# A change to a kernel

A Trainium2 kernel in Tile for eight cores. Each change is traced through the code before it is run; then its result is given, and at the end why.

## The inputs

From the reference program:

~~~python
D_MODEL = 2048
BATCH = 1
SEQ = 256
DEPTH = 2
N_MIXERS = 2
PLE_DIM = 256
D_FF = ((8 * D_MODEL // 3 + 255) // 256) * 256
EPS = 1e-6
GM_WIDTH = D_MODEL
GM_CHUNK = 128
GM_HEAD_DIM = 128
GM_HEADS = GM_WIDTH // GM_HEAD_DIM
S5_WIDTH = D_MODEL
S5_GROUP = 16
S5_GROUPS = S5_WIDTH // S5_GROUP
S5_STATE = 64
DT_MIN = 1e-3
DT_MAX = 1e-1
N_A = (DEPTH + 1) // 2
N_B = DEPTH // 2
kernel_name = "hybrid_gmlp_s5_interleaved_trunk"
~~~

The reference program's inputs, by name, type and shape, before any split over the cores:

~~~text
x: bfloat16 [1, 256, 2048]
p: bfloat16 [2, 1, 256, 256]
norm_mix: bfloat16 [2, 2048]
norm_ffn: bfloat16 [2, 2048]
norm_ple: bfloat16 [2, 2048]
norm_final: bfloat16 [2048]
gm_w_in: bfloat16 [1, 2048, 4096]
gm_ln_g: bfloat16 [1, 2048]
gm_ln_b: bfloat16 [1, 2048]
gm_w_s: bfloat16 [1, 16, 128, 128]
gm_b_s: bfloat16 [1, 16, 128]
gm_w_out: bfloat16 [1, 2048, 2048]
s5_w_in: bfloat16 [1, 2048, 2048]
s5_a_re: bfloat16 [1, 128, 64]
s5_a_im: bfloat16 [1, 128, 64]
s5_log_dt: bfloat16 [1, 128]
s5_b_re: bfloat16 [1, 128, 64, 16]
s5_b_im: bfloat16 [1, 128, 64, 16]
s5_c_re: bfloat16 [1, 128, 16, 64]
s5_c_im: bfloat16 [1, 128, 16, 64]
s5_d: bfloat16 [1, 2048]
s5_w_out: bfloat16 [1, 2048, 4096]
ffn_w1: bfloat16 [2, 2048, 5632]
ffn_w3: bfloat16 [2, 2048, 5632]
ffn_w2: bfloat16 [2, 5632, 2048]
ple_w_gate: bfloat16 [2, 2048, 2048]
ple_w_proj: bfloat16 [2, 256, 2048]
~~~

## The kernel

This version passes the check below. Parts that the changes do not touch are left out, as marked.

~~~python
import math
import concourse.bass as bass
import concourse.tile as tile
from concourse import mybir
BF = mybir.dt.bfloat16
F32 = mybir.dt.float32
HF = mybir.dt.float16
AF = mybir.ActivationFunctionType
OP = mybir.AluOpType
AX = mybir.AxisListType
C8 = ("core_a", "core_b", "hbm")
# ... lines 12 to 18 stand in the diff
UP = 32.0
S_X = (2.0 ** -8, 2.0 ** -12, 2.0 ** -7, 2.0 ** -9, 2.0 ** -13)
GROUPS = [list(range(8))]
def input_shard_spec():
    return {
        "norm_ffn": (None, C8),
        "norm_ple": (None, C8),
        "norm_final": (C8,),
        "gm_ln_g": (None, C8),
        "gm_ln_b": (None, C8),
        "gm_w_s": (None, C8, None, None),
        "gm_b_s": (None, C8, None),
        "gm_w_out": (None, None, C8),
        "s5_w_in": (None, None, C8),
        "s5_a_re": (None, C8, None),
        "s5_a_im": (None, C8, None),
        "s5_log_dt": (None, C8),
        "s5_b_re": (None, C8, None, None),
        "s5_b_im": (None, C8, None, None),
        "s5_c_re": (None, C8, None, None),
        "s5_c_im": (None, C8, None, None),
        "s5_d": (None, C8),
        "ffn_w1": (None, None, C8),
        "ffn_w3": (None, None, C8),
        "ffn_w2": (None, C8, None),
        "ple_w_gate": (None, None, C8),
        "ple_w_proj": (None, None, C8),
    }
class K:
    def __init__(self, tc, ins, out):
        self.tc, self.nc, self.ins, self.out = tc, tc.nc, ins, out
# ... lines 50 to 56 stand in the diff
            n *= s
        acc, prev = n, None
        for q, m in reversed(self.wd):
            acc += m
# ... lines 61 to 67 stand in the diff
                reason="weight pacing")
        self.wd.append((d, n))
        return d
    def mm(self, ps, pairs, start=True, stop=True):
        n = len(pairs)
        for i, (l, r) in enumerate(pairs):
            self.nc.tensor.matmul(ps, l, r, start=start and i == 0, stop=stop and i == n - 1)
    def ts(self, out, in0, s1, op0, s2=None, op1=None, eng=None, **kw):
        e = eng or self.nc.vector
        if op1 is None:
# ... lines 78 to 88 left out
class Plan:
    def __init__(self):
        self.steps, self.by = [], {}
    def add(self, label, fn, pe=0.0, after=(), at=0.0, prio=0):
        assert label not in self.by, label
        st = dict(label=label, fn=fn, pe=pe, after=list(after), at=at, prio=prio, n=len(self.steps))
        self.steps.append(st)
        self.by[label] = st
    def order(self):
        done, todo, free, out = {}, list(self.steps), 0.0, []
        while todo:
            best = None
            for st in todo:
                if any(x not in done for x, _ in st["after"]):
                    continue
                r = max([st["at"]] + [done[x] + d for x, d in st["after"]])
                t = max(r, free) if st["pe"] else r
                key = (t, st["prio"], st["n"])
                if best is None or key < best[0]:
# ... lines 108 to 110 left out
            if st["pe"]:
                free = done[st["label"]]
            out.append((key[0], st))
            todo.remove(st)
        return out
def bc(ap, shape):
    return ap.to_broadcast(list(shape))
def kernel(tc, ins, outs):
    k = K(tc, ins, outs[0])
    PS = bass.MemoryType.PSUM
# ... lines 121 to 140 stand in the diff
    VRc = cst.tile([40, 128], BF, name="VRc")
    LDr = cst.tile([40, 2], BF, name="LDr")
    V.memset(VRc[:], 0.0)
    A.dma_start(out=VRa[:], in_=nm[0].rearrange("(r c) -> r c", c=128))
    A.dma_start(out=VRb[10:12, :], in_=ins["gm_ln_g"][:].rearrange("l (r c) -> (l r) c", c=128))
    A.dma_start(out=VRb[12:14, :], in_=ins["gm_ln_b"][:].rearrange("l (r c) -> (l r) c", c=128))
    A.dma_start(out=VRb[2:6, :], in_=ins["norm_ffn"][:].rearrange("l (r c) -> (l r) c", c=128))
    A.dma_start(out=VRb[6:10, :], in_=ins["norm_ple"][:].rearrange("l (r c) -> (l r) c", c=128))
    gmv = wts.tile([128, 16, 256], BF, name="gmv", tag="w8", bufs=4)
# ... lines 150 to 202 stand in the diff
        for i in range(5):
            w = wts.tile([128, D], BF, name=f"w2_{l}{i}", tag=f"w2_{i}")
            k.wload(w[:], v[128 * i:128 * i + 128, :])
# ... lines 206 to 227 stand in the diff
                    base=0, channel_multiplier=1)
    idb = cst.tile([128, 128], BF, name="idb")
    V.tensor_copy(out=idb[:], in_=idf[:])
    idh = cst.tile([128, 128], HF, name="idh")
    V.tensor_copy(out=idh[:], in_=idf[:])
    oneb = cst.tile([128, 128], BF, name="oneb")
    V.memset(oneb[:], 1.0)
    mhalf = cst.tile([128, 1], F32, name="mhalf")
    V.memset(mhalf[:], -0.5)
    UZ = [actp.tile([128, 2, 4, 4, 32], HF, name=f"uz{h}") for h in range(2)]
    for h in range(2):
        G.memset(UZ[h][:], 0.0)
    VT = cst.tile([128, 16], F32, name="VT")
    VB = cst.tile([128, 14], F32, name="VB")
    VC = cst.tile([128, 40], F32, name="VC")
    VU = cst.tile([128, 8], F32, name="VU")
# ... lines 244 to 247 left out
    def prep_vt():
        ps = psm.tile([128, 16], BF, name=f"p_{k.lbl}", tag="sm")
        T.transpose(ps[:], VRa[:], idb[0:16, 0:16])
        V.tensor_copy(out=VT[:], in_=ps[:])
    def prep_vb():
        ps = psm.tile([128, 14], BF, name=f"p_{k.lbl}", tag="sm")
        T.transpose(ps[:], VRb[:], idb[0:14, 0:14])
# ... lines 255 to 258 left out
    def prep_vc():
        V.tensor_copy(out=VRc[32:40, :].rearrange("r (g p) -> r g p", g=2),
                      in_=bc(LDr[32:40, :].unsqueeze(2), [8, 2, 64]))
        ps = psm.tile([128, 40], BF, name=f"p_{k.lbl}", tag="sm")
        T.transpose(ps[:], VRc[:], idb[0:40, 0:40])
        V.tensor_copy(out=VC[:], in_=ps[:])
    AGT = [[actp.tile([128, 8 * 258], HF, name=f"agb{h}{i}") for i in range(2)] for h in range(2)]
# ... lines 266 to 268 left out
    STB = [[actp.tile([128, 8, 1], F32, name=f"stb{h}{i}") for i in range(5)] for h in range(2)]
    LNB = [actp.tile([128, 8, 2], F32, name=f"lnb{h}") for h in range(2)]
    shared = [t[:] for h in range(2) for t in AGT[h] + [LNB[h]] + STB[h]]
    nsem = 2 * (1 + 7 + 4 + 5 + 1)
    with tc.collective(replica_groups=GROUPS, shared_outs=shared, sems=nsem) as cc:
        sems = list(cc.sems)
        def ag(dst, src, pat="R p a b -> S p R a b", kind="repeat"):
            r = sems.pop(0)
            inc = cc.remote_dma_broadcast_einops(dst, src, remote_sem=r, **{kind: pat})
            cc.wait_inc(r, inc, acquire=[dst])
        hT = [actp.tile([128, 16, 128], HF, name=f"hT{h}", tag=f"hT{h}") for h in range(2)]
# ... lines 280 to 283 left out
        vt, ut = [None, None], [None, None]
        WcT = cst.tile([128, 2, 128], BF, name="WcT")
        Tb = cst.tile([128, 2, 128], F32, name="Tb")
        pT = cst.tile([128, 2, 2, 256], BF, name="pT")
        pp0, pp1, ppg = [None, None], [None, None], [None, None]
        def kslice(buf, i):
            return buf[:, i // 2, i % 2, :]
        def acttile(h):
            return actp.tile([128, 2, 128], F32, name="xr", tag=f"xr{h}", bufs=2)
        def xgtile(h):
            return actp.tile([128, 2, 128], HF, name="xg", tag=f"xg{h}", bufs=2)
        def f1(name):
            return tmp.tile([128, 2, 128], F32, name=name, tag="k1", bufs=7)
        def trans(h, b):
            ps = pf.tile([128, 8, 128], BF, name=f"p_{k.lbl}", tag="f")
            for i in range(8):
                T.transpose(ps[:, i, :], xin[h][:, (8 * b + i) * 128:(8 * b + i + 1) * 128], idb[:])
            k.tt(hT[h][:, 8 * b:8 * b + 8, :], ps[:],
                 bc(VT[:, 8 * b:8 * b + 8].unsqueeze(2), [128, 8, 128]), OP.mult)
        def stat0(h):
            ss = tmp.tile([128, 1], F32, name="ss")
            k.act(AGT[h][1][:, 0:D].bitcast(BF), xin[h][:], AF.Square, accum_out=ss[:])
            k.ts(ss[:], ss[:], 1.0 / D, OP.mult, EPS, OP.add)
            rr = tmp.tile([128, 1], F32, name="rr0")
            k.tt(rr[:], ss[:], mhalf[:], OP.pow, eng=G)
            r0[h] = rr
        def bcast(rr, h):
            ps = psm.tile([128, 128], F32, name=f"p_{k.lbl}", tag="sm")
            T.matmul(ps[:], bc(rr[:], [128, 128]), idf[:], start=True, stop=True)
            rb = tmp.tile([128, 128], F32, name=f"rb{h}")
# ... lines 314 to 317 left out
        def res0(h):
            ps = psm.tile([128, 2, 128], BF, name=f"p_{k.lbl}", tag="sm")
            for j in range(2):
                T.transpose(ps[:, j, :], xown[:, h, 128 * j:128 * j + 128], idb[:])
            xres[h] = acttile(h)
            A.copy(out=xres[h][:], in_=ps[:])
            mk_xpg(h, g_ffn[0])
        def mk_xpg(h, g):
            xpg[h] = tmp.tile([128, 2, 128], F32, name="xpg", tag=f"xpg{h}", bufs=1)
# ... lines 327 to 333 stand in the diff
            sq = tmp.tile([128, 256], F32, name="vsq", tag="k1", bufs=7)
            k.act(v_[:], ps[:], AF.Gelu_apprx_tanh, scale=r0[h][:], accum_out=st[:, 0:1])
            k.act(sq[:], v_[:], AF.Square, accum_out=st[:, 1:2])
            pay = actp.tile([128, 2], F32, name=f"vpay{h}")
            k.ts(pay[:], st[:], 1.0 / D, OP.mult)
# ... lines 339 to 345 stand in the diff
            k.tt(u_[:], ps[:], bc(rb0[h][:].unsqueeze(1), [128, 2, 128]), OP.mult)
            k.act(u_[:], u_[:], AF.Gelu_apprx_tanh)
            ut[h] = u_
        def prep_ws():
            bss = f1("bss")
            k.ts(bss[:], bsb[:], S_UV, OP.mult)
            ps = psm.tile([128, 2, 128], BF, name=f"p_{k.lbl}", tag="sm")
            for j in range(2):
                T.transpose(ps[:, j, :], wsr[:, j, :], idb[:])
# ... lines 355 to 358 left out
        def prep_ws2(bss):
            ps2 = psm.tile([128, 2, 128], F32, name=f"p_{k.lbl}", tag="sm")
# ... lines 361 to 364 left out
        def gm_ln(h):
            ms = tmp.tile([128, 2], F32, name=f"d_{k.lbl}", tag="ms")
            V.tensor_reduce(out=ms[:], in_=LNB[h][:].rearrange("p r c -> p c r"), axis=AX.X, op=OP.add)
            m2 = tmp.tile([128, 1], F32, name="m2")
            k.tt(m2[:], ms[:, 0:1], ms[:, 0:1], OP.mult)
            va = tmp.tile([128, 1], F32, name="va")
            k.stt(va[:], ms[:, 1:2], EPS, m2[:], OP.add, OP.subtract)
            rs = tmp.tile([128, 1], F32, name="rs")
            k.tt(rs[:], va[:], mhalf[:], OP.pow, eng=G)
            vn = tmp.tile([128, 256], HF, name="vn")
            k.ts(vn[:], vt[h][:], ms[:, 0:1], OP.subtract, rs[:], OP.mult)
            vn_[h] = vn
        def gm_mix(h):
            vn = vn_[h]
            ps = psm.tile([128, 2, 128], F32, name=f"p_{k.lbl}", tag="sm")
# ... lines 380 to 388 left out
        def sq_res(h):
            XSQ[h] = tmp.tile([128, 2, 128], BF, name="xsq")
            k.act(XSQ[h][:], xres[h][:], AF.Square)
        def send_stats(h, si):
            ps = psm.tile([128, 1], F32, name=f"p_{k.lbl}", tag="sm")
            k.mm(ps[:], [(XSQ[h][:, j, :], oneb[:, 0:1]) for j in range(2)])
            pay = actp.tile([128, 1], F32, name=f"stp{h}{si}")
            k.ts(pay[:], ps[:], S_X[si] ** 2 / D, OP.mult, EPS / 8 * S_X[si] ** 2, OP.add)
            ag(STB[h][si][:], pay[:], "R p c -> S p R c")
        RR = {}
        def recv_rr(h, si):
            ms = tmp.tile([128, 1], F32, name=f"d_{k.lbl}", tag="msr")
            V.tensor_reduce(out=ms[:], in_=STB[h][si][:].rearrange("p r c -> p c r"), axis=AX.X, op=OP.add)
            rr = tmp.tile([128, 1], F32, name="rrr")
            k.tt(rr[:], ms[:], mhalf[:], OP.pow, eng=G)
            RR[h, si] = rr
# ... lines 405 to 411 stand in the diff
            for j in range(2):
                k.stt(xg[:, j, :], ps[:, j, :], gu_ffn[0][:, j:j + 1], xpg[h][:, j, :], OP.mult, OP.add)
            ag(AGB[h][1], xg[:])
            xn = acttile(h)
            k.stt(xn[:], ps[:], UP, xres[h][:], OP.mult, OP.add)
            xres[h] = xn
            sq_res(h)
            mk_xpg(h, g_ple[0])
        ffb, fps = {}, {}
        def ffn_tiles(l, b):
# ... lines 422 to 431 stand in the diff
                    w = W13[l][kk // 4]
                    T.matmul(ent[0][:, slot, :], w[:, kk % 4, c:c + 128], kslice(buf, kk),
                             start=ent[1], stop=kk == 15, skip_group_check=True)
                    ent[1] = False
        def ffn_act(l, h, b, si):
            ps = fps[l, h, b][0]
            rb = RB[h, si]
            if b == 0:
                ffb[h] = actp.tile([128, 6, 128], HF, name="ff", tag=f"ff{h}")
# ... lines 441 to 450 left out
            regs = [(slice(0, 128), slice(0, n))] + ([(slice(0, 64), slice(1, 2))] if b == 2 else [])
# ... lines 452 to 458 left out
        def ffn_out(l, h, b, abuf):
            j, rs = b // 2, range(4 * (b % 2), 4 * (b % 2) + 4)
            if b == 0:
                asrc[l, h] = actp.tile([128, 2, 8, 128], HF, name="as", tag=f"hT{h}")
            src = asrc[l, h]
            ps = pf.tile([128, 4, 128], F32, name=f"p_{k.lbl}", tag="f")
            first = True
            for kk in range(6):
                for i, r in enumerate(rs):
                    c = 128 * (2 * r + j)
                    T.matmul(ps[:, i, :], W2[l][kk][:, c:c + 128], ffb[h][:, kk, :],
                             start=first, stop=kk == 5, skip_group_check=True)
                    first = False
            dst = src[:, j, rs[0]:rs[0] + 4]
            if b % 2 == 0:
                A.copy(out=dst, in_=ps[:])
            else:
                V.tensor_copy(out=dst, in_=ps[:])
                ag(abuf[:, j], src[:, j], "R p S t -> S p R t", kind="rearrange")
        T3 = {}
        def ffn_red(l, h, j, abuf, gbuf, gnext):
            av = abuf[:, j]
            t1 = tmp.tile([128, 4, 128], HF, name=f"d_{k.lbl}", tag="k1", bufs=7)
            t2 = tmp.tile([128, 2, 128], HF, name="t2", tag="k1", bufs=7)
# ... lines 483 to 489 left out
            if j == 1:
# ... lines 491 to 495 left out
                if gnext is not None:
                    mk_xpg(h, gnext)
        def prep_pT(l):
            ps = psm.tile([128, 2, 256], BF, name=f"p_{k.lbl}", tag="sm")
            for kt in range(2):
                for h in range(2):
                    T.transpose(ps[:, kt, 128 * h:128 * h + 128], praw[:, l, h, 128 * kt:128 * kt + 128], idb[:])
            A.copy(out=pT[:, l], in_=ps[:])
        def prep_pp0(h):
            ps = psm.tile([128, 2, 128], F32, name=f"p_{k.lbl}", tag="sm")
            for j in range(2):
                k.mm(ps[:, j, :], [(wpj[:, 0, kt, 128 * j:128 * j + 128], pT[:, 0, kt, 128 * h:128 * h + 128])
                                   for kt in range(2)])
            t = actp.tile([128, 2, 128], F32, name=f"pp0{h}", tag=f"v{h}")
            A.mul(out=t[:], in_=ps[:], mul=0.5)
            pp0[h] = t
        def prep_pp1(h):
            ps = psm.tile([128, 256], F32, name=f"p_{k.lbl}", tag="sm")
            k.mm(ps[:], [(pT[:, 1, kt, 128 * h:128 * h + 128], wpj[:, 1, kt, :]) for kt in range(2)])
            t = actp.tile([128, 256], F32, name=f"pp1{h}", tag=f"u{h}")
            A.mul(out=t[:], in_=ps[:], mul=0.5)
            pp1[h] = t
        def ple0(h, buf, gbuf, si_in):
            rb = RB[h, si_in]
            ps = PS_[h]
# ... lines 521 to 524 left out
            for j in range(2):
                k.ts(pg[:, j, :], pp0[h][:, j, :], g_mix1[:, j:j + 1], OP.mult)
# ... lines 527 to 530 left out
            t2 = f1("pt2")
            k.stt(t2[:], th[:], 1.0, pp0[h][:], OP.add, OP.mult)
            xn = acttile(h)
            k.tt(xn[:], t2[:], xres[h][:], OP.add)
            xres[h] = xn
            sq_res(h)
            mk_xpg(h, g_ffn[1])
# ... lines 538 to 544 stand in the diff
        def s5_u(h, si):
            rb, ps = RB[h, si], PS_[h]
            u_ = actp.tile([128, 2, 4, 32], HF, name=f"s5u{h}")
            for j in range(2):
                k.tt(u_[:, j].rearrange("p s k -> p k s"),
                     ps[:, j, :].rearrange("p (k s) -> p k s", s=4),
                     rb[:].rearrange("p (k s) -> p k s", s=4), OP.mult)
            for q in range(4):
                r = slice(32 * q, 32 * q + 32)
                if q % 2 == 0:
                    V.tensor_copy(out=UZ[h][r, :, :, q, :], in_=u_[r])
                else:
# ... lines 557 to 563 stand in the diff
                         [(TAB["BT"][:, m, ri, 3 - s, :], UZ[h][:, m, s]) for s in range(4)])
# ... lines 565 to 571 stand in the diff
                for lag in range(4):
                    T.matmul(psY[:, m, lag:4, :].rearrange("p s k -> p (s k)"),
                             TAB["KL"][:, m, lag, :], uf[:, 0:32 * (4 - lag)], start=first, stop=False,
                             skip_group_check=True)
                    first = False
            PY[h] = psY
        def s5_scan(h):
            psB = PB[h]
            cos, sin = TAB["COS"], TAB["SIN"]
            b4 = lambda a: bc(a.unsqueeze(1), [128, 2, 8, 32])
            k2 = lambda n, f=32: tmp.tile([128, 2, 8, f], F32, name=n, tag="k2", bufs=4)
            X1, X2, Dt = k2(f"d_{k.lbl}"), k2("X2"), k2("Dt", 33)
            k.tt(X1[:], psB[:], b4(cos[:, :, 1:33]), OP.mult)
            k.tt(X2[:], psB[:], b4(sin[:, :, 1:33]), OP.mult)
            if h == 0:
                V.memset(Dt[:, :, :, 0:1], 0.0)
            else:
# ... lines 589 to 591 left out
                q = tmp.tile([128, 4, 8, 1], F32, name="cq")
# ... lines 593 to 606 left out
            P1 = tmp.tile([128, 2, 8, 32], HF, name="P1", tag="k1", bufs=7)
            P2 = tmp.tile([128, 2, 8, 32], HF, name="P2", tag="k1", bufs=7)
# ... lines 609 to 611 left out
        def s5_c(h, gbuf):
            P1, P2 = PP[h]
            psY, XC = PY[h], TAB["XC"]
            for m in range(2):
                for s in range(4):
                    for (ty, src, ri) in ((0, P1, 0), (1, P1, 1), (0, P2, 1), (1, P2, 0)):
                        for q in range(4):
                            T.matmul(psY[32 * q:32 * q + 32, m, s, :], XC[:, ty, m, s, 32 * q:32 * q + 32],
# ... lines 620 to 623 left out
            k.act(gt[:].rearrange("p m (k s) -> p m s k", s=4), psY[:], AF.Gelu_apprx_tanh)
            ag(gbuf, gt[:])
        GT = {}
        def s5_gate(h):
            th, t0 = f1("sth"), f1("st0")
            k.act(th[:], PS_[h][:], AF.Tanh, scale=0.5)
            k.ts(t0[:], th[:], 0.5, OP.mult, 0.5, OP.add)
            GT[h] = t0
        def s5_val(h, gbuf):
            g = g_ffn[1]
            t1 = f1("st1")
            k.tt(t1[:], PS_[h][:], GT[h][:], OP.mult)
# ... lines 636 to 645 left out
        def ple1_x(h):
            ps = psm.tile([128, 256], F32, name=f"p_{k.lbl}", tag="sm")
            for j in range(2):
                T.transpose(ps[:, 128 * j:128 * j + 128], xres[h][:, j, :], idf[:])
            X5[h] = tmp.tile([128, 256], F32, name="x5t", tag="k1", bufs=7)
            A.copy(out=X5[h][:], in_=ps[:])
        def ple1(h, buf, si):
# ... lines 653 to 659 stand in the diff
            t1 = k1("lt1")
            k.stt(t1[:], th[:], 1.0, pp1[h][:], OP.add, OP.mult)
            x6 = k1("x6")
            k.tt(x6[:], t1[:], X5[h][:], OP.add)
            pay = actp.tile([128, 258], BF, name=f"fpay{h}")
            sq = k1("lsq")
            ss = tmp.tile([128, 1], F32, name="lss")
            k.act(sq[:], x6[:], AF.Square, accum_out=ss[:])
            k.tt(pay[:, 0:256], x6[:], gfb[:], OP.mult)
            k.ts(pay[:, 256:258].bitcast(F32), ss[:], 1.0 / D, OP.mult, EPS / 8, OP.add)
            ag(FIN[h].bitcast(mybir.dt.uint16), pay[:].bitcast(mybir.dt.uint16), "R p c -> S p R c")
        def final(h):
            ms = tmp.tile([128, 1], F32, name=f"d_{k.lbl}", tag="fms")
            sv_ = FIN[h][:, :, 256:258].bitcast(F32)
            V.tensor_reduce(out=ms[:], in_=sv_.rearrange("p r c -> p c r"), axis=AX.X, op=OP.add)
            rr = tmp.tile([128, 1], F32, name="frr")
            k.tt(rr[:], ms[:], mhalf[:], OP.pow, eng=G)
            o = actp.tile([128, 8, 256], BF, name="o", tag=f"hT{h}")
            for q in range(2):
                k.ts(o[:, 4 * q:4 * q + 4, :], FIN[h][:, 4 * q:4 * q + 4, 0:256], rr[:], OP.mult)
                S.dma_start(out=out[0, 128 * h:128 * h + 128, 1024 * q:1024 * q + 1024],
                            in_=o[:, 4 * q:4 * q + 4, :].rearrange("p r c -> p (r c)"))
        P = Plan()
        M = 0.067
        EX = 4.2
        prev = None
        def seq(label, fn, pe, after, at=0.0, prio=0):
# ... lines 687 to 697 stand in the diff
            seq(f"v{h}", lambda h=h: gm_v(h), 2.3, [(f"tr{h}1", 1.5), (f"st{h}", 0)], 7.0)
            seq(f"rbi{h}", lambda h=h: rb_in(h), 0.1, [(f"v{h}", 0)])
            seq(f"u{h}", lambda h=h: gm_u(h), 2.2, [(f"rbi{h}", 0)], 12.5, 1)
            seq(f"res{h}", lambda h=h: res0(h), 0.2, [(f"u{h}", 0.2)], 13.5, 2)
            seq(f"ln{h}", lambda h=h: gm_ln(h), 0, [(f"v{h}", 3.8), (f"u{h}", 0)])
            seq(f"mix{h}", lambda h=h: gm_mix(h), 0.15, [(f"ln{h}", 1.3), ("ws2", 0.5)])
            seq(f"go{h}", lambda h=h: gm_out(h), 2.2, [(f"mix{h}", 4.0), (f"res{h}", 0)], 17.0)
            si = 0
            L0 = f"go{h}"
            for l in range(2):
# ... lines 708 to 729 stand in the diff
                    ks = range(c1, 16)
# ... lines 731 to 757 stand in the diff
                        [(L0, 4.2), (f"x5{h}", 0), (f"rr{h}{si}", 0)])
                    seq(f"fin{h}", lambda h=h: final(h), 0, [(f"ple1{h}", 5.0)])
                    continue
                seq(f"rb{h}{si}", lambda h=h, si=si: recv_rb(h, si), 0.1, [(f"rr{h}{si}", 0.8)])
                seq(f"pl{h}0", lambda h=h: mm_feat(h, 0, PLE[0], AGB[h][1], "ps_pl"), 16 * M, [(L0, 4.2)])
# ... lines 763 to 769 stand in the diff
                        [(f"ple{h}", 4.6)] if j == 0 else [(f"si{h}0", 0)])
                seq(f"su{h}", lambda h=h: s5_u(h, 2), 0, [(f"si{h}1", 0), (f"rb{h}2", 0)])
                seq(f"sb{h}", lambda h=h: s5_bu(h), 1.1, [(f"su{h}", 1.5), ("prep", 0)])
                seq(f"sk{h}", lambda h=h: s5_kl(h), 0.5, [(f"sb{h}", 0)])
                seq(f"sc{h}", lambda h=h: s5_scan(h), 0, [(f"sb{h}", 0)] + ([("sc0", 0)] if h else []))
                seq(f"sy{h}", lambda h=h: s5_c(h, AGB[h][1]), 2.2, [(f"sc{h}", 5.5), (f"sk{h}", 0)])
                for j in range(2):
                    seq(f"sg{h}{j}", lambda h=h, j=j: mm_feat(h, j, s5o[1], AGB[h][1], "ps_sg"), 16 * M,
                        [(f"sy{h}", 4.0)] if j == 0 else [(f"sg{h}0", 0)])
                seq(f"sga{h}", lambda h=h: s5_gate(h), 0, [(f"sg{h}1", 0)])
                for j in range(2):
                    seq(f"sv{h}{j}", lambda h=h, j=j: mm_feat(h, j, s5o[0], AGB[h][1], "ps_sv2"), 16 * M,
                        [(f"sg{h}1" if j == 0 else f"sv{h}0", 0), (f"sga{h}", 0)])
                seq(f"sva{h}", lambda h=h: s5_val(h, AGB[h][0]), 0, [(f"sv{h}1", 0)])
                L0 = f"sva{h}"
        seq("ws1", lambda: bssbox.append(prep_ws()), 0.2, [("v0", 0)], 10.0, 1)
        seq("ws2", lambda: prep_ws2(bssbox[0]), 0.1, [("ws1", 1.5)], 0, 1)
        last = "vc"
        for l in range(2):
            seq(f"pT{l}", lambda l=l: prep_pT(l), 0.4, [("mix1", 0)], 36.0 + l, 3)
        for h in range(2):
            seq(f"pp0{h}", lambda h=h: prep_pp0(h), 0.3, [("pT0", 0.6)], 0, 3)
            seq(f"pp1{h}", lambda h=h: prep_pp1(h), 0.3, [("pT1", 0.6)], 0, 3)
        seq("prep0", lambda: next(gen), 0, [("vc", 0.5), ("mix1", 0.5)])
        last = "prep0"
        for i in range(1, NPREP):
            seq(f"prep{i}" if i < NPREP - 1 else "prep", lambda: next(gen, None), PREP_PE.get(i, 0),
                [(last, PREP_GAP)], 0, 4)
            last = f"prep{i}"
        plan = P.order()
        for t, st in plan:
            k.lbl = st["label"]
            print("PLAN %s %.2f %.2f" % (st["label"], t, st["pe"]))
            st["fn"]()
def prep_s5(k, cst, s5p, tmp, psm, par, Braw, Craw, idb, idh, idf, s5d, TAB):
# ... lines 805 to 807 left out
    def t(shape, dt=F32, tag=None, bufs=1):
        n[0] += 1
        return s5p.tile([128] + list(shape), dt, name=f"s5_{n[0]}", tag=tag or f"s5_{n[0]}", bufs=bufs)
    def big(dt=F32):
        return tmp.tile([128, 4, 8, 16], dt, name="s5w", tag="k2", bufs=4)
    LD, AR, AI = par[:, 2], par[:, 0], par[:, 1]
    BX = t([2, 4, 8, 2, 16], HF, tag="big0")
    XC = t([2, 4, 8, 2, 16], HF, tag="big2")
# ... lines 816 to 846 left out
    def reduce2pi(ang, shape):
        q = t(shape, tag="ws", bufs=4)
# ... lines 849 to 860 left out
    ang = t([8, 33], tag="ws", bufs=4)
# ... lines 862 to 919 left out
    for ri, (x, y_, op) in enumerate(((Mr, Mi, OP.subtract), (Mi, Mr, OP.add))):
        s1, s2 = big(), big()
        k.tt(s1[:], bj(Braw[:, 0]), ec(x[:]), OP.mult)
        yield
        k.tt(s2[:], bj(Braw[:, 1]), ec(y_[:]), OP.mult)
        yield
        for g in range(2):
            pp = slice(64 * g, 64 * g + 64)
            k.tt(BX[pp, ri, :, :, g, :], s1[pp], s2[pp], op)
            yield
    V.tensor_reduce(out=fm[:, 0:1], in_=lo[:], axis=AX.X, op=OP.add)
    k.ts(fm[:, 1:2], fm[:, 0:1], -1.0, OP.mult, 1.0, OP.add)
    Cm = t([2, 2, 2, 64], BF)
    for g in range(2):
        A.mul(out=Cm[:, :, :, g, :], in_=Craw[:], mul=fm[:, g:g + 1])
    yield
    psc = psm.tile([128, 2, 2, 128], BF, name=f"p_{k.lbl}", tag="sm")
# ... lines 937 to 948 left out
    for ty, (x, y_) in enumerate(((Lr, Li), (Li, Lr))):
        s1, s2 = big(), big()
# ... lines 951 to 954 left out
        for g in range(2):
            pp = slice(64 * g, 64 * g + 64)
# ... lines 957 to 962 left out
    BXf = BX[:].rearrange("p r j a g c -> p r j a (g c)")
    BT = t([2, 2, 4, 128], HF, tag="big1")
    for m in range(2):
        psb = psm.tile([128, 2, 4, 128], HF, name=f"p_{k.lbl}", tag="sm")
        for ri in range(2):
            for j in range(4):
                T.transpose(psb[:, ri, j, :], BXf[:, ri, j, 4 * m:4 * m + 4, :].rearrange("p q f -> p (q f)"), idh[:])
        A.copy(out=BT[:, m], in_=psb[:])
        yield
    KL = cst.tile([128, 2, 4, 128], HF, name="KL", tag="praw")
    for m in range(2):
        psk = psm.tile([128, 4, 128], F32, name=f"p_{k.lbl}", tag="sm")
        for lag in range(4):
            bx = lambda ri: BXf[:, ri, lag, 4 * m:4 * m + 4, :].rearrange("p q f -> p (q f)")
            k.mm(psk[:, lag, :], [(bx(0), CT[:, 0, m, :]), (bx(1), nCi[:, m, :])])
        kf = tmp.tile([128, 4, 4, 32], F32, name="kf", tag="k2", bufs=4)
        k.tt(kf[:], psk[:].rearrange("p l (q f) -> p l q f", q=4),
             bc(qm[:].unsqueeze(1).unsqueeze(3), [128, 4, 4, 32]), OP.mult)
        kv = kf[:].rearrange("p l q f -> p l (q f)")
        k.stt(KL[:, m, 0, :], idf[:], s5d[:, m:m + 1], kv[:, 0], OP.mult, OP.add)
        A.copy(out=KL[:, m, 1:4, :], in_=kv[:, 1:4])
        yield
    TAB.update(BT=BT, KL=KL, COS=COS, SIN=SIN, RT=RT, SN=SN,
               XC=XC[:].rearrange("p y s (m q) g c -> p y m s (q g c)", m=2))
~~~

## The check

Each version is built for the chip and then run in the instruction-level simulator with its race detector on. The run must end, and the outputs must be finite and agree with the reference within bounds. A version can fail by a data race, a semaphore race, a deadlock, NaN or inf, wrong values, a read of memory that it has not written, or a refusal by the build. The simulator fills memory that was never written with NaN and refuses most reads of bytes that still belong to an earlier tile. Tile gives a tile its slot at its first write; tiles of one tag take their slots in the order in which the code first writes them, while other ready work may be reordered; a deadlock over slots is found when the kernel is built. The race detector takes semaphore waits and drains, with what follows from them, as order. Queue order serves between TensorE's matmuls and transposes, except in the row-tile case below; on another engine it does not order a compute instruction's write after an earlier compute instruction's read, whatever the distance. It also counts as data races, when nothing orders them, two engines on one PSUM bank and 32-partition quadrant, reads included; two matmuls from different row tiles of one tiling mode into one bank and quadrant; and two Pool instructions in which different Q7 cores both read or both write the same 16 partitions, the cores being counted from each operand's start partition. A wait on an engine's compute instruction covers its earlier compute instructions. Most reads of SBUF or PSUM bytes last written under another tensor's name are refused, padding included.

## Change 1, to the kernel above

~~~diff
--- before.py
+++ after.py
@@ -12,7 +12,7 @@
 D = 2048
 FF = 704
 EPS = 1e-6
-WINDOW = 1500000
+WINDOW = 1100000
 NPREP, PREP_GAP, PREP_PE = 46, 0.65, {}
 S_UV = 2.0 ** -5
 S_FF = 2.0 ** -6
@@ -50,7 +50,7 @@
         self.wd = []
     def tl(self, pool, shape, dt, name, **kw):
         return pool.tile(list(shape), dt, name=name, **kw)
-    def wload(self, out, in_, hold=None):
+    def wload(self, out, in_, free=False):
         d = self.nc.sync.dma_start(out=out, in_=in_)
         n = 2
         for s in in_.shape:
@@ -61,7 +61,8 @@
             if acc > WINDOW:
                 prev = q
                 break
-        for q in ([prev] if prev is not None else []) + ([hold] if hold is not None else []):
+        if prev is not None and not free:
+            q = prev
             self.tc.add_manual_dep(
                 d.ins, q.ins.name,
                 mybir.DependencyInfo(mybir.DependencyClass.Sync, mybir.DependencyReason.DATA),
@@ -121,20 +122,18 @@
     with tc.tile_pool(name="cst", bufs=1) as cst, tc.tile_pool(name="wts", bufs=1) as wts, \
          tc.tile_pool(name="act", bufs=1) as actp, tc.tile_pool(name="tmp", bufs=2) as tmp, \
          tc.tile_pool(name="s5t", bufs=1) as s5p, \
-         tc.tile_pool(name="pf", bufs=2, space=PS) as pf, \
-         tc.tile_pool(name="pmm", bufs=2, space=PS) as pmm, \
+         tc.tile_pool(name="pf", bufs=6, space=PS) as pf, \
          tc.tile_pool(name="psm", bufs=2, space=PS) as psm, \
-         tc.tile_pool(name="ps5", bufs=2, space=PS) as ps5, \
          tc.manual_schedule():
-        build(k, cst, wts, actp, tmp, s5p, pf, pmm, psm, ps5)
-def build(k, cst, wts, actp, tmp, s5p, pf, pmm, psm, ps5):
+        build(k, cst, wts, actp, tmp, s5p, pf, psm)
+def build(k, cst, wts, actp, tmp, s5p, pf, psm):
     tc, nc, ins, out = k.tc, k.nc, k.ins, k.out
     V, A, G, T, S = nc.vector, nc.scalar, nc.gpsimd, nc.tensor, nc.sync
     X = ins["x"][0]
+    xin = [s5p.tile([128, D], BF, name=f"xin{h}", tag=f"big{h}") for h in range(2)]
+    k.wload(xin[0][:], X[0:128, :])
     pid = nc.sync.partition_id()
     own = lambda n=256, base=0: bass.ds(pid * n + base, n)
-    xin = [s5p.tile([128, D], BF, name=f"xin{h}", tag=f"big{h}") for h in range(2)]
-    S.dma_start(out=xin[0][:], in_=X[0:128, :])
     nm = ins["norm_mix"]
     VRa = cst.tile([16, 128], BF, name="VRa")
     VRb = cst.tile([14, 128], BF, name="VRb")
@@ -150,53 +149,35 @@
     gmu = wts.tile([128, 16, 256], BF, name="gmu", tag="w8", bufs=4)
     gwin = ins["gm_w_in"][0].rearrange("(k p) c -> p k c", p=128)
     for i in range(2):
-        S.dma_start(out=gmv[:, 8 * i:8 * i + 8, :], in_=gwin[:, 8 * i:8 * i + 8, own(256, D)])
-    S.dma_start(out=xin[1][:], in_=X[128:256, :])
+        k.wload(gmv[:, 8 * i:8 * i + 8, :], gwin[:, 8 * i:8 * i + 8, own(256, D)], free=True)
+    k.wload(xin[1][:], X[128:256, :], free=True)
     wsr = cst.tile([128, 2, 128], BF, name="wsr")
-    S.dma_start(out=wsr[:], in_=ins["gm_w_s"][0].rearrange("h t s -> t h s"))
     bsb = cst.tile([128, 2, 128], BF, name="bsb")
-    S.dma_start(out=VRb[0:2, :], in_=nm[1][own()].rearrange("(r c) -> r c", c=128))
-    S.dma_start(out=bsb[:], in_=ins["gm_b_s"][0].partition_broadcast(128))
-    for i in range(2):
-        S.dma_start(out=gmu[:, 8 * i:8 * i + 8, :], in_=gwin[:, 8 * i:8 * i + 8, own(256, 0)])
     xown = cst.tile([128, 2, 256], BF, name="xown")
-    S.dma_start(out=xown[:], in_=X.rearrange("(h p) c -> p h c", p=128)[:, :, own()])
     gmo = wts.tile([128, 16, 256], BF, name="gmo", tag="w8", bufs=4)
-    v = ins["gm_w_out"][0].rearrange("(k p) c -> p k c", p=128)
-    for i in range(2):
-        k.wload(gmo[:, 8 * i:8 * i + 8, :], v[:, 8 * i:8 * i + 8, :])
-    S.dma_start(out=VRc[0:2, :], in_=ins["s5_d"][:].rearrange("l (r c) -> (l r) c", c=128))
-    S.dma_start(out=VRc[16:24, :], in_=ins["s5_a_re"][0].rearrange("(r g) p -> r (g p)", g=2))
-    S.dma_start(out=VRc[24:32, :], in_=ins["s5_a_im"][0].rearrange("(r g) p -> r (g p)", g=2))
-    S.dma_start(out=LDr[32:40, :], in_=ins["s5_log_dt"][0].rearrange("(r g) -> r g", g=2))
     Braw = s5p.tile([128, 2, 8, 16], BF, name="Braw")
-    S.dma_start(out=Braw[:, 0], in_=ins["s5_b_re"][0].rearrange("(r g) p c -> (g p) r c", g=2))
-    S.dma_start(out=Braw[:, 1], in_=ins["s5_b_im"][0].rearrange("(r g) p c -> (g p) r c", g=2))
     Craw = s5p.tile([128, 2, 2, 64], BF, name="Craw")
-    S.dma_start(out=Craw[:, 0], in_=ins["s5_c_re"][0].rearrange("(m g) c p -> (g c) m p", m=2))
-    S.dma_start(out=Craw[:, 1], in_=ins["s5_c_im"][0].rearrange("(m g) c p -> (g c) m p", m=2))
     praw = cst.tile([128, 2, 2, 256], BF, name="praw", tag="praw")
     wpj = wts.tile([128, 2, 2, 256], BF, name="wpj")
     gfb = cst.tile([128, 256], BF, name="gfb")
-    W13, W2, PLE, s5o, s5i_ = {}, {}, {}, {}, {}
+    W13, W2, PLE, s5o = {}, {}, {}, {}
     w2pad = wts.tile([128, D], BF, name="w2pad")
     G.memset(w2pad[64:128, :], 0.0)
-    def w8(name, view, dst):
-        t = wts.tile([128, 16, 256], BF, name=name, tag="w8", bufs=4)
+    def w8(name, view, cols=slice(0, 256), t=None):
+        t = t or wts.tile([128, 16, 256], BF, name=name, tag="w8", bufs=4)
         for i in range(2):
-            k.wload(t[:, 8 * i:8 * i + 8, :], view[:, 8 * i:8 * i + 8])
+            k.wload(t[:, 8 * i:8 * i + 8, :], view[:, 8 * i:8 * i + 8, cols])
         return t
-    def load_w13(l):
-        W13[l] = []
-        v1 = ins["ffn_w1"][l].rearrange("(k p) c -> p k c", p=128)
-        v3 = ins["ffn_w3"][l].rearrange("(k p) c -> p k c", p=128)
-        for c in range(4):
-            w = wts.tile([128, 4, 2 * FF], BF, name=f"w13_{l}{c}", tag=f"w13_{c}")
-            ks = slice(4 * c, 4 * c + 4)
-            k.wload(w[:, :, 0:FF], v1[:, ks, :])
-            k.wload(w[:, :, 768:768 + 640], v3[:, ks, 0:640])
-            k.wload(w[:, :, FF:768], v3[:, ks, 640:FF])
-            W13[l].append(w)
+    kp = lambda ap: ap.rearrange("(k p) c -> p k c", p=128)
+    def load_w13(l, c):
+        v1, v3 = kp(ins["ffn_w1"][l]), kp(ins["ffn_w3"][l])
+        w = wts.tile([128, 4, 2 * FF], BF, name=f"w13_{l}{c}", tag=f"w13_{c}")
+        W13.setdefault(l, []).append(w)
+        for q in range(2):
+            a, b = slice(2 * q, 2 * q + 2), slice(4 * c + 2 * q, 4 * c + 2 * q + 2)
+            k.wload(w[:, a, 0:FF], v1[:, b, :])
+            k.wload(w[:, a, 768:768 + 640], v3[:, b, 0:640])
+        k.wload(w[:, :, FF:768], v3[:, 4 * c:4 * c + 4, 640:FF])
     def load_w2(l):
         W2[l] = []
         v = ins["ffn_w2"][l]
@@ -206,22 +187,37 @@
             W2[l].append(w)
         k.wload(w2pad[0:64, :], v[640:704, :])
         W2[l].append(w2pad)
-    load_w13(0)
-    S.dma_start(out=praw[:], in_=ins["p"][:].rearrange("l o (h t) c -> t (l o) h c", t=128))
-    S.dma_start(out=wpj[:], in_=ins["ple_w_proj"][:].rearrange("l (t p) c -> p l t c", p=128))
-    S.dma_start(out=gfb[:], in_=ins["norm_final"][0:256].partition_broadcast(128))
+    k.wload(VRb[0:2, :], nm[1][own()].rearrange("(r c) -> r c", c=128))
+    w8("gmu", gwin, own(256, 0), gmu)
+    k.wload(wsr[:], ins["gm_w_s"][0].rearrange("h t s -> t h s"))
+    k.wload(bsb[:], ins["gm_b_s"][0].partition_broadcast(128))
+    k.wload(xown[:], X.rearrange("(h p) c -> p h c", p=128)[:, :, own()])
+    w8("gmo", kp(ins["gm_w_out"][0]), slice(0, 256), gmo)
+    load_w13(0, 0)
+    k.wload(VRc[0:2, :], ins["s5_d"][:].rearrange("l (r c) -> (l r) c", c=128))
+    k.wload(VRc[16:24, :], ins["s5_a_re"][0].rearrange("(r g) p -> r (g p)", g=2))
+    k.wload(VRc[24:32, :], ins["s5_a_im"][0].rearrange("(r g) p -> r (g p)", g=2))
+    k.wload(LDr[32:40, :], ins["s5_log_dt"][0].rearrange("(r g) -> r g", g=2))
+    load_w13(0, 1)
+    load_w13(0, 2)
+    k.wload(Braw[:, 0], ins["s5_b_re"][0].rearrange("(r g) p c -> (g p) r c", g=2))
+    k.wload(Braw[:, 1], ins["s5_b_im"][0].rearrange("(r g) p c -> (g p) r c", g=2))
+    k.wload(Craw[:, 0], ins["s5_c_re"][0].rearrange("(m g) c p -> (g c) m p", m=2))
+    k.wload(Craw[:, 1], ins["s5_c_im"][0].rearrange("(m g) c p -> (g c) m p", m=2))
+    load_w13(0, 3)
     load_w2(0)
-    PLE[0] = w8("ple0", ins["ple_w_gate"][0].rearrange("(k p) c -> p k c", p=128), None)
-    s5i = w8("s5i", ins["s5_w_in"][0].rearrange("(k p) c -> p k c", p=128), None)
-    v = ins["s5_w_out"][0].rearrange("(k p) c -> p k c", p=128)
+    k.wload(praw[:], ins["p"][:].rearrange("l o (h t) c -> t (l o) h c", t=128))
+    k.wload(wpj[:], ins["ple_w_proj"][:].rearrange("l (t p) c -> p l t c", p=128))
+    k.wload(gfb[:], ins["norm_final"][0:256].partition_broadcast(128))
+    PLE[0] = w8("ple0", kp(ins["ple_w_gate"][0]))
+    s5i = w8("s5i", kp(ins["s5_w_in"][0]))
     for s in (1, 0):
-        s5o[s] = wts.tile([128, 16, 256], BF, name=f"s5o{s}", tag="w8", bufs=4)
-        for i in range(2):
-            k.wload(s5o[s][:, 8 * i:8 * i + 8, :], v[:, 8 * i:8 * i + 8, own(256, D * s)])
+        s5o[s] = w8(f"s5o{s}", kp(ins["s5_w_out"][0]), own(256, D * s))
     def late_loads():
-        load_w13(1)
+        for c in range(4):
+            load_w13(1, c)
         load_w2(1)
-        PLE[1] = w8("ple1", ins["ple_w_gate"][1].rearrange("(k p) c -> p k c", p=128), None)
+        PLE[1] = w8("ple1", kp(ins["ple_w_gate"][1]))
     idf = cst.tile([128, 128], F32, name="idf")
     G.memset(idf[:], 1.0)
     G.affine_select(out=idf[:], in_=idf[:], pattern=[[-1, 128]], compare_op=OP.is_equal, fill=0.0,
@@ -327,7 +323,7 @@
             for j in range(2):
                 k.ts(xpg[h][:, j, :], xres[h][:, j, :], g[:, j:j + 1], OP.mult)
         def gm_v(h):
-            ps = pmm.tile([128, 256], F32, name=f"p_{k.lbl}", tag="mm")
+            ps = pf.tile([128, 256], F32, name=f"p_{k.lbl}", tag="f")
             k.mm(ps[:], [(hT[h][:, i, :], gmv[:, i, :]) for i in range(16)])
             v_ = actp.tile([128, 256], F32, name=f"v{h}", tag=f"v{h}")
             st = tmp.tile([128, 2], F32, name="vst")
@@ -339,7 +335,7 @@
             vt[h] = v_
             ag(LNB[h][:], pay[:], "R p c -> S p R c")
         def gm_u(h):
-            ps = pmm.tile([128, 2, 128], F32, name=f"p_{k.lbl}", tag="mm")
+            ps = pf.tile([128, 2, 128], F32, name=f"p_{k.lbl}", tag="f")
             for j in range(2):
                 k.mm(ps[:, j, :], [(gmu[:, i, 128 * j:128 * j + 128], hT[h][:, i, :]) for i in range(16)])
             u_ = actp.tile([128, 2, 128], F32, name=f"u{h}", tag=f"u{h}")
@@ -405,7 +401,7 @@
         def recv_rb(h, si):
             RB[h, si] = bcast(RR[h, si], h)
         def gm_out(h):
-            ps = pmm.tile([128, 2, 128], F32, name=f"p_{k.lbl}", tag="mm")
+            ps = pf.tile([128, 2, 128], F32, name=f"p_{k.lbl}", tag="f")
             for j in range(2):
                 k.mm(ps[:, j, :], [(gmo[:, i, 128 * j:128 * j + 128], kslice(AGB[h][0], i)) for i in range(16)])
             xg = xgtile(h)
@@ -422,10 +418,9 @@
             if b < 2:
                 return [(2 * ii + s, 768 * s + 128 * (2 * b + ii)) for ii in range(2) for s in range(2)]
             return [(0, 512), (1, 768 + 512), (2, 640)]
-        def ffn_mm(l, h, b, tiles, ks, buf, pools):
+        def ffn_mm(l, h, b, tiles, ks, buf):
             if (l, h, b) not in fps:
-                pool, tag = pools[b]
-                fps[l, h, b] = [pool.tile([128, 4, 128], F32, name=f"p_{k.lbl}", tag=tag), True]
+                fps[l, h, b] = [pf.tile([128, 4, 128], F32, name=f"p_{k.lbl}", tag="f"), True]
             ent = fps[l, h, b]
             for slot, c in tiles:
                 for kk in ks:
@@ -538,7 +533,7 @@
         PS_ = {}
         def mm_feat(h, j, w, buf, name):
             if j == 0:
-                PS_[h] = pmm.tile([128, 2, 128], F32, name=f"p_{k.lbl}", tag="mm")
+                PS_[h] = pf.tile([128, 2, 128], F32, name=f"p_{k.lbl}", tag="f")
             k.mm(PS_[h][:, j, :], [(w[:, i, 128 * j:128 * j + 128], kslice(buf, i)) for i in range(16)])
         TAB = {}
         Zt, US, PB, PY, PP = [None, None], {}, {}, {}, {}
@@ -557,7 +552,7 @@
                     A.copy(out=UZ[h][r, :, :, q, :], in_=u_[r])
             US[h] = u_
         def s5_bu(h):
-            psB = ps5.tile([128, 2, 8, 32], F32, name=f"p_{k.lbl}", tag="s5")
+            psB = pf.tile([128, 2, 8, 32], F32, name=f"p_{k.lbl}", tag="f")
             for m in range(2):
                 for ri in range(2):
                     k.mm(psB[:, ri, 4 * m:4 * m + 4, :],
@@ -565,7 +560,7 @@
             PB[h] = psB
         def s5_kl(h):
             u_ = US[h]
-            psY = ps5.tile([128, 2, 4, 32], F32, name=f"p_{k.lbl}", tag="s5")
+            psY = pf.tile([128, 2, 4, 32], F32, name=f"p_{k.lbl}", tag="f")
             first = True
             for m in range(2):
                 uf = u_[:, m].rearrange("p s k -> p (s k)")
@@ -653,7 +648,7 @@
             k1 = lambda n: tmp.tile([128, 256], F32, name=n, tag="k1", bufs=7)
             rh = tmp.tile([128, 1], F32, name="rh")
             k.ts(rh[:], RR[h, si][:], 0.5, OP.mult)
-            ps = pmm.tile([128, 256], F32, name=f"p_{k.lbl}", tag="mm")
+            ps = pf.tile([128, 256], F32, name=f"p_{k.lbl}", tag="f")
             k.mm(ps[:], [(kslice(buf, i), PLE[1][:, i, :]) for i in range(16)])
             th = k1("lth")
             k.act(th[:], ps[:], AF.Tanh, scale=rh[:])
@@ -687,11 +682,11 @@
             P.add(label, fn, pe, after, at, prio)
         gen = prep_s5(k, cst, s5p, tmp, psm, par, Braw, Craw, idb, idh, idf, s5d, TAB)
         bssbox = []
-        seq("vt", prep_vt, 0.1, [], 3.4)
-        seq("vb", prep_vb, 0.1, [("tr01", 0)], 7.0)
+        seq("vt", prep_vt, 0.1, [], 2.4)
+        seq("vb", prep_vb, 0.1, [("u0", 0)], 9.0)
         seq("vc", prep_vc, 0.1, [("u1", 0)], 17.0)
         for h in range(2):
-            at = 4.0 if h == 0 else 9.0
+            at = 3.6 if h == 0 else 8.5
             for b in range(2):
                 seq(f"tr{h}{b}", lambda h=h, b=b: trans(h, b), 0.85, [("vt", 0)] + ([(f"tr{h}0", 0)] if b else []), at)
             seq(f"st{h}", lambda h=h: stat0(h), 0, [(f"tr{h}0", 0)])
@@ -708,22 +703,19 @@
                 buf_in, abuf, gbuf = (AGB[h][1], A2B[h][0], AGB[h][1]) if l == 0 else (AGB[h][0], A2B[h][1], AGB[h][0])
                 si = 0 if l == 0 else 3
                 seq(f"ss{h}{si}", lambda h=h, si=si: send_stats(h, si), 0.1, [(L0, 1.4)])
-                seq(f"rr{h}{si}", lambda h=h, si=si: recv_rr(h, si), 0, [(f"ss{h}{si}", 3.6)])
+                seq(f"rr{h}{si}", lambda h=h, si=si: recv_rr(h, si), 0, [(f"ss{h}{si}", 2.6)])
                 seq(f"rb{h}{si}", lambda h=h, si=si: recv_rb(h, si), 0.1, [(f"rr{h}{si}", 0.8)])
-                c1 = 12 if (l == 0 and h == 0) else 0
-                pools = [(pf, "f"), (pf, "f"), (pmm, "mm") if c1 else (pf, "f")]
+                c1 = 12 if l == 0 else 0
                 pr = [(L0, EX)]
-                if l == 0 and h == 1:
-                    pr.append(("w2_003", 0))
                 if l == 1 and h == 1:
                     pr.append(("w2_103", 0))
                 last = None
                 for c in range(c1 // 4):
                     for b in range(3):
                         lab = f"f{l}{h}c{c}{b}"
-                        seq(lab, lambda l=l, h=h, b=b, c=c, buf=buf_in, pools=pools:
-                            ffn_mm(l, h, b, ffn_tiles(l, b), range(4 * c, 4 * c + 4), buf, pools),
-                            M * 4 * (4 if b < 2 else 3), pr if last is None else [(last, 0)], 20.0 + 4.5 * c)
+                        seq(lab, lambda l=l, h=h, b=b, c=c, buf=buf_in:
+                            ffn_mm(l, h, b, ffn_tiles(l, b), range(4 * c, 4 * c + 4), buf),
+                            M * 4 * (4 if b < 2 else 3), pr if last is None else [(last, 0)], 21.0 + 5.5 * c, h)
                         last = lab
                 for b in range(3):
                     tl = ffn_tiles(l, b)
@@ -731,27 +723,27 @@
                     groups = [tl] if c1 else [[t] for t in tl]
                     for gi, tg in enumerate(groups):
                         lab = f"f{l}{h}{b}{gi}"
-                        seq(lab, lambda l=l, h=h, b=b, tg=tg, ks=ks, buf=buf_in, pools=pools:
-                            ffn_mm(l, h, b, tg, ks, buf, pools),
-                            M * len(tg) * len(ks), pr if last is None else [(last, 0)], 33.0 if c1 else 0)
+                        seq(lab, lambda l=l, h=h, b=b, tg=tg, ks=ks, buf=buf_in:
+                            ffn_mm(l, h, b, tg, ks, buf),
+                            M * len(tg) * len(ks), pr if last is None else [(last, 0)], 37.0 if c1 else 0, h)
                         last = lab
                     seq(f"fa{l}{h}{b}", lambda l=l, h=h, b=b, si=si: ffn_act(l, h, b, si), 0,
                         [(last, 0), (f"rb{h}{si}", 0)])
                 for b in range(4):
                     lab = f"w2_{l}{h}{b}"
                     seq(lab, lambda l=l, h=h, b=b, abuf=abuf: ffn_out(l, h, b, abuf), 24 * M,
-                        [(last, 1.6 if b == 0 else 0), (f"fa{l}{h}2", 0)])
+                        [(last, 1.6 if b == 0 else 0), (f"fa{l}{h}2", 0)], 46.5 if l == 0 else 0, h)
                     last = lab
                 if l == 0 and h == 1:
                     P.add("late", late_loads, 0, [(last, 0)])
                 for j in range(2):
                     seq(f"red{l}{h}{j}", lambda l=l, h=h, j=j, abuf=abuf, gbuf=gbuf:
                         ffn_red(l, h, j, abuf, gbuf, g_mix1 if l == 0 else None), 0,
-                        [(f"w2_{l}{h}{2 * j + 1}", 3.6)] + ([(f"red{l}{h}0", 0)] if j else []))
+                        [(f"w2_{l}{h}{2 * j + 1}", 3.2)] + ([(f"red{l}{h}0", 0)] if j else []))
                 L0 = f"red{l}{h}1"
                 si += 1
                 seq(f"ss{h}{si}", lambda h=h, si=si: send_stats(h, si), 0.1, [(L0, 2.2)])
-                seq(f"rr{h}{si}", lambda h=h, si=si: recv_rr(h, si), 0, [(f"ss{h}{si}", 3.0)])
+                seq(f"rr{h}{si}", lambda h=h, si=si: recv_rr(h, si), 0, [(f"ss{h}{si}", 2.6)])
                 if l == 1:
                     seq(f"x5{h}", lambda h=h: ple1_x(h), 0.4, [(f"ss{h}{si}", 0)])
                     seq(f"ple1{h}", lambda h=h, si=si, gbuf=gbuf: ple1(h, gbuf, si), 2.2,
@@ -763,7 +755,7 @@
                 seq(f"pl{h}1", lambda h=h: mm_feat(h, 1, PLE[0], AGB[h][1], "ps_pl"), 16 * M, [(f"pl{h}0", 0)])
                 seq(f"ple{h}", lambda h=h: ple0(h, None, AGB[h][0], 1), 0, [(f"pl{h}1", 0), (f"rb{h}1", 0), (f"pp0{h}", 0)])
                 seq(f"ss{h}2", lambda h=h: send_stats(h, 2), 0.1, [(f"ple{h}", 2.6)])
-                seq(f"rr{h}2", lambda h=h: recv_rr(h, 2), 0, [(f"ss{h}2", 3.0)])
+                seq(f"rr{h}2", lambda h=h: recv_rr(h, 2), 0, [(f"ss{h}2", 2.6)])
                 seq(f"rb{h}2", lambda h=h: recv_rb(h, 2), 0.1, [(f"rr{h}2", 0.8)])
                 for j in range(2):
                     seq(f"si{h}{j}", lambda h=h, j=j: mm_feat(h, j, s5i, AGB[h][0], "ps_si"), 16 * M,
~~~

### Trace

1. Hunks in order.
 - `WINDOW` 1500000 → 1100000. `wload` loses `hold` and gains `free`.
 - PSUM pools: pf 2, pmm 2, psm 2, ps5 2 become pf 6 and psm 2.
 - All loads go through `wload` in a new order; `load_w13` is split per chunk and halved along k; `w8` gains `cols` and `t`.
 - gm_v, gm_u, gm_out, mm_feat, s5_bu, s5_kl, ple1 and ffn_mm take tag "f" of pf.
 - Plan: new `at` times and delays. `c1 = 12` for both halves of layer 0; the `w2_003` gate on half 1 goes; FFN steps get priority `h`; layer-0 w2 steps start at 46.5 or later.

2. PSUM space. 6 + 2 = 8 banks. The largest "f" tiles, psB (2·8·32·4 = 2048 bytes), the FFN tile (4·128·4 = 2048) and trans (8·128·2 = 2048), each fit a bank.

3. Can the six "f" slots run out? In layer 0 each half holds three FFN tiles: 3 + 3 = 6. Half 1 starts only after go1, whose tile is read inside its own step. The next "f" tile of a half is its w2 tile, after `fa{l}{h}2`, when that half's three have been read. In S5 a half holds psB and psY, two at most. An FFN half beside that makes five. The six slots suffice.

4. Accumulation. Each FFN tile has its own bank. `ent[1]` gives start to its first matmul only, and later chunks add without start, so interleaving two halves clears nothing of the other's bank.

5. Weight loads. w13 halves: `a` = 0:2 and 2:4, `b` = 4c:4c+2 and 4c+2:4c+4; columns 0:704 and 768:1408, then 704:768 over all four rows. Together they cover 1408 = 2·FF. gmu and gmo keep their tiles through `t`. praw, wpj, gfb, VRc, LDr, Braw and Craw are all still written before their readers in program order. prep_vb is moved after u0; dependency tracking orders VRb[0:2] in any case.

6. Program order comes from `P.order()`. A step with PE time gets `t = max(r, free)`, and one without gets `t = r`. The smallest `(t, prio, n)` is emitted first. Lines 108 to 110 are left out; the uses `done[x] + d` and `free = done[...]` fit an end time of t + pe. Which tag depends on this order? `praw` (cst, bufs=1, tag "praw") shares its single slot with `KL = cst.tile(..., tag="praw")`. praw is last read by `prep_pT(0)` and `prep_pT(1)`. KL is first written near the end of the prep generator. So both pT steps should be emitted before that prep step.

7. When is KL written? By hand: v0 7.0–9.3, rbi0, tr10 and tr11 to about 11.1, u0 12.5–14.7, vb 14.8, v1 to 17.1, rbi1 17.2, u1 to 19.4, vc 19.5, ws2 19.6. mix0 is about 20.1. ln1 is at 17.1 + 3.8 = 20.9, so mix1 is about 22.2–22.35. prep0 is at about 22.85. Prep steps have zero PE time (`PREP_PE` is empty), so they advance by 0.65 whatever the tensor queue does. Of the 46 calls, TAB.update must be reached by index 45, after two KL yields, so KL's first write is at index 43 or lower: at most 22.85 + 43·0.65 ≈ 50.8.

8. When are the pT steps emitted? They have `at` 36 and 37, PE time 0.4 and priority 3. With equal `t = free` they lose to every ready PE step of lower priority number, so they need a true PE gap between 36 and 50.8.
 - go0 is about 24.25–26.45, go1 to 28.65.
 - f00 starts at 26.45 + 4.2 = 30.65. One chunk over three b's is 1.072 + 1.072 + 0.804 = 2.95. Chunks c0, c1, c2 end near 33.6, 36.5 and 39.5; the final part (`at` 37) ends near 42.5. All priority 0.
 - f01 is ready from 28.65 + 4.2 = 32.85 with priority 1. All its `at` values (21, 26.5, 32, 37) are past by 42.5, so it has 4·2.95 = 11.8 of ready work.
 - It runs from 42.5 until about 46.7, when w2_00 (at 46.5, priority 0) takes 4·1.608 = 6.4, to about 53. f01 then continues to about 62.
 
 Small stat steps only fill the queue further.

9. So there is no PE gap between 36 and 50.8. pT0 and pT1 are emitted at about 60 at the earliest, roughly ten units after KL. Does rounding matter? The margin is far larger than the 0.1 steps ignored. In the earlier version half 1 waited on `("w2_003", 0)`, so after f00 ended near 42.5 the 1.6 delay before w2_000 left a gap in which pT0 and pT1 came, ahead of 50.8. The removed gate carried that order implicitly.

10. Does the inverted order really stop? `k.stt(KL[:, m, 0, :], ...)` on VectorE needs the slot of praw, which is released only after the transposes of both pT steps. VectorE stands at that instruction, and ScalarE at `A.copy(out=KL[:, m, 1:4, :], ...)`. psk of m=1 holds one "sm" bank, since its reader `k.tt(kf...)` comes behind the stuck stt. pT0's "sm" tile is evacuated by `A.copy(out=pT[:, l], ...)`, behind the stuck ScalarE copy. pT1 therefore cannot get an "sm" bank, so praw's last read never runs. `tc.manual_schedule()` keeps the instructions of ScalarE and VectorE in the written order, so neither gets past. The cycle closes: KL waits for praw, praw for pT1, and pT1 for work behind KL.

11. Remaining places. RR ("rrr", bufs 2) and XSQ (bufs 2) hold one tile per half at most, because each next statistic follows the read of the previous one. Layer-1 half 1 keeps its `w2_103` gate. Shorter receive delays only shift the order; the waits stay.

12. Weighing. Capacity, accumulation and load coverage hold up. The certain fault is the shared "praw" slot: KL is traced before praw's last readers, a slot cycle that the build should find before any simulation. The forecast is a deadlock, the uncertainty being the hidden order lines and the hand-computed times.

Verdict before the run: it deadlocks (chance of passing: 10 in 100).

### Result

The version deadlocked.

~~~text
concourse.bass_interp.DeadlockException: Deadlock detected!
Tile KL_1041 (needed by I-1054, InstTensorCopy from kernel.py::975) is waiting for a slot of tag 'praw' of pool 'cst' (bufs=1); all of that tag's slots are held by praw_143.
Tile w13_11_1547 (needed by I-1548, InstDMACopy from kernel.py::54) is waiting for a slot of tag 'w13_1' of pool 'wts' (bufs=1); all of that tag's slots are held by w13_01_166.
Tile p_w2_003_1178 (needed by I-1179, InstMatmult from kernel.py::464) is waiting for a slot of tag 'f' of pool 'pf' (bufs=6); all of that tag's slots are held by p_f01c00_986, p_f01c01_1024, p_f01c02_1055, p_w2_000_1098, p_w2_001_1124, p_w2_002_1152.
If the tiles on a line above must be live at the same time, raise bufs= for their tag or give some of them another tag.
Core 0, ins I-1078, InstTensorTensor from kernel.py::83 deadlocked waiting for instruction I-1053, InstTensorScalarPtr from kernel.py::85 to start in instruction I-1078
Core 0, ins I-1079, InstTensorScalarPtr from kernel.py::85 deadlocked waiting for instruction I-1078, InstTensorTensor from kernel.py::83 to complete in instruction I-1079
Core 0, ins I-1080, InstTensorCopy from kernel.py::975 deadlocked waiting for instruction I-1078, InstTensorTensor from kernel.py::83 to complete in instruction I-1080
Core 0, ins I-1080, InstTensorCopy from kernel.py::975 deadlocked waiting for instruction I-1054, InstTensorCopy from kernel.py::975 to start in instruction I-1080
Core 0, ins I-1123, InstTensorCopy from kernel.py::469 deadlocked waiting for instruction I-1080, InstTensorCopy from kernel.py::975 to start in instruction I-1123
Core 0, ins I-1149, InstTensorCopy from kernel.py::471 deadlocked waiting for instruction I-1079, InstTensorScalarPtr from kernel.py::85 to start in instruction I-1149
Core 0, ins I-1150, InstRemoteDMABroadcastHostgenTriggerAnt from kernel.py::273 deadlocked waiting for instruction I-1149, InstTensorCopy from kernel.py::471 to complete in instruction I-1150
[cut]
~~~

## Trying a fix

Steps 7 to 10 of the trace found this fault. In the message `KL_1041` waits for `praw_143`, held for the `pT` steps; the full `f` tag at `p_w2_003_1178` and the wait of `w13_11_1547` follow from it. This repair puts both `pT` steps ahead of KL. `ple1` lacks its `pp1` edge likewise.

~~~diff
--- before.py
+++ after.py
@@ -748,5 +748,5 @@
                     seq(f"x5{h}", lambda h=h: ple1_x(h), 0.4, [(f"ss{h}{si}", 0)])
                     seq(f"ple1{h}", lambda h=h, si=si, gbuf=gbuf: ple1(h, gbuf, si), 2.2,
-                        [(L0, 4.2), (f"x5{h}", 0), (f"rr{h}{si}", 0)])
+                        [(L0, 4.2), (f"x5{h}", 0), (f"rr{h}{si}", 0), (f"pp1{h}", 0)])
                     seq(f"fin{h}", lambda h=h: final(h), 0, [(f"ple1{h}", 5.0)])
                     continue
@@ -779,5 +779,5 @@
         last = "vc"
         for l in range(2):
-            seq(f"pT{l}", lambda l=l: prep_pT(l), 0.4, [("mix1", 0)], 36.0 + l, 3)
+            seq(f"pT{l}", lambda l=l: prep_pT(l), 0.4, [("mix1", 0)], 36.0 + l, -1)
         for h in range(2):
             seq(f"pp0{h}", lambda h=h: prep_pp0(h), 0.3, [("pT0", 0.6)], 0, 3)
@@ -787,5 +787,5 @@
         for i in range(1, NPREP):
             seq(f"prep{i}" if i < NPREP - 1 else "prep", lambda: next(gen, None), PREP_PE.get(i, 0),
-                [(last, PREP_GAP)], 0, 4)
+                [(last, PREP_GAP)] + ([("pT1", 0)] if i == 20 else []), 0, 4)
             last = f"prep{i}"
         plan = P.order()
~~~

Priority -1 places both transposes near 36 to 38 in the plan, and the edge on prep step 20 makes them precede the later KL write whatever the times. By the tile numbers KL comes after `f01c01`, likely near step 32. No space is added. The main risk is a second fault in the new interleaving of the halves, in the shared `k1` tag or the left-out buffer lines, which the deadlock hid. Chance of passing: 77 in 100.

The patched version passed the check.

The run confirms that KL no longer waits for a slot which `praw` cannot give back; the patched version was not run on a chip. It cures the fault for the check. Priority -1, the edge on step 20 and the `pp1` edge were not tested apart. That step 20 lies before KL rests partly on left-out yields. Given up: `pT` yielding to ready FFN work, and about two plan units before prep step 20.

## Why change 1 failed

A tag's tiles take slots in the order of the code, as the check above states, and a slot is freed only after its holder's last access. With one slot under `praw`, neither `pT` step may therefore stand behind work that waits for KL's first write, and emitting both before that write ensures it. Before the change the `w2_003` gate on half 1 protected this order: it left TensorE a gap in the plan near 42.5, and priority 3 was enough there.

On a chip. The build stops while the instructions are being ordered, so no program exists and nothing reaches a chip.

The trace in hindsight. The forecast was right, and steps 6 to 9 reached the cause. The failing run confirms the inversion, and the patched version passed.

Step 10: "pT1 therefore cannot get an "sm" bank" is not the printed cycle. TensorE stops earlier, at a w2 tile that gets no "f" slot, because the earlier w2 tiles' evacuations stand behind KL's writes. The printed lines name no "sm" wait.

Step 9: "roughly ten units after KL" is too small. On the trace's clock f01c01 starts near 43.6 and f01c02 near 44.6, and the tile numbers put KL between them, about 25 before pT; 50.8 was only a bound. The old order, with pT near 42.5, thus had a margin of about one unit.

Step 8: "to about 62" should be 42.5 + 11.8 + 6.4 = 60.7.

Step 1: "All loads go through `wload`" is too wide. The printed `A.dma_start` loads, such as that of `VRa`, stay outside it; this does not touch the cause.

Step 3 stands when evacuations proceed. Steps 6 and 7 partly rested on left-out lines.

To carry over. When a change to plan gates or priorities moves TensorE work, check every single-slot tag shared by two tiles: the last reader of the first must still be emitted before the first write of the second, or at least not stand behind work that waits for that write.
